# A change to a kernel

A Trainium2 kernel in Tile. Each change is traced through the code before it is run; then its result is given, and at the end why.

## The inputs

From the reference program:

~~~python
D_MODEL = 1024
BATCH = 1
SEQ = 512
DEPTH = 1
ATTN_HEADS = D_MODEL // 256
ATTN_HEAD_DIM = 64
ATTN_V_DIM = 2 * ATTN_HEAD_DIM
ATTN_QK_WIDTH = ATTN_HEADS * 2 * ATTN_HEAD_DIM
ATTN_V_WIDTH = ATTN_HEADS * ATTN_V_DIM
Q_BLOCK = 128
NEG_INF = -1e30
REL_BUCKETS = 32
REL_MAX_DISTANCE = 128
SSM_GROUP_CH = 16
SSM_WIDTH = D_MODEL // 2
SSM_GROUPS = SSM_WIDTH // SSM_GROUP_CH
SSM_STATE = 64
SSM_DT_MIN = 1e-3
SSM_DT_MAX = 1e-1
SSM_EIG_MAX_RE = -1e-4
N_BRANCHES = 2
SPLIT_Q = ATTN_QK_WIDTH
SPLIT_K = SPLIT_Q + ATTN_QK_WIDTH
SPLIT_V = SPLIT_K + ATTN_V_WIDTH
SPLIT_U = SPLIT_V + SSM_WIDTH
IN_WIDTH = SPLIT_U + N_BRANCHES * D_MODEL
MOE_GROUPS = 4
MOE_EXPERTS_PER_GROUP = 8
MOE_EXPERTS = MOE_GROUPS * MOE_EXPERTS_PER_GROUP
MOE_TOP_K = 2
MOE_D_FF = D_MODEL // 2
MOE_BLOCK = 256
NORM_EPS = 1e-6
SUBLN_EPS = 1e-5
kernel_name = 'hybrid_diffattn_s5_hiermoe_block'
~~~

The reference program's inputs, by name, type and shape:

~~~text
x: float32 [1, 512, 1024]
c: float32 [1, 1024]
w_ada: float32 [1, 1024, 6144]
b_ada: float32 [1, 6144]
norm1_g: float32 [1, 1024]
w_in: float32 [1, 1024, 4096]
rel_bias: float32 [32, 4]
lambda_q1: float32 [1, 64]
lambda_k1: float32 [1, 64]
lambda_q2: float32 [1, 64]
lambda_k2: float32 [1, 64]
subln_g: float32 [1, 128]
ssm_lambda_re: float32 [1, 32, 64]
ssm_lambda_im: float32 [1, 32, 64]
ssm_log_step: float32 [1, 32]
ssm_b_re: float32 [1, 32, 64, 16]
ssm_b_im: float32 [1, 32, 64, 16]
ssm_c_re: float32 [1, 32, 16, 64]
ssm_c_im: float32 [1, 32, 16, 64]
ssm_d: float32 [1, 32, 16]
w_glu: float32 [1, 512, 1024]
w_proj_attn: float32 [1, 512, 1024]
w_proj_ssm: float32 [1, 512, 1024]
w_out: float32 [1, 1024, 1024]
norm2_g: float32 [1, 1024]
w_router_group: float32 [1, 1024, 4]
b_router_group: float32 [1, 4]
w_router_expert: float32 [1, 4, 1024, 8]
b_router_expert: float32 [1, 4, 8]
w_expert_in: float32 [1, 32, 1024, 1024]
w_expert_out: float32 [1, 32, 512, 1024]
final_g: float32 [1024]
~~~

## The kernel

This version passes the check below. Parts that the changes do not touch are left out, as marked.

~~~python
import math
from contextlib import ExitStack
import concourse.bass as bass
import concourse.tile as tile
from concourse import mybir
from concourse._compat import with_exitstack
F32 = mybir.dt.float32
F32R = mybir.dt.float32r
BF16 = mybir.dt.bfloat16
I32 = mybir.dt.int32
AF = mybir.ActivationFunctionType
OP = mybir.AluOpType
AX = mybir.AxisListType
PSUM = bass.MemoryType.PSUM
DRAM = bass.MemoryType.DRAM
T, D = 512, 1024
KC = D // 128
NT = T // 128
NE = 32
CAP = 64
H = 4
NST = 16
MAGIC = 12582912.0
TWO_PI = 2.0 * math.pi
# ... lines 25 to 28 left out
LAMBDA_INIT = 0.8 - 0.6 * math.exp(-0.3 * 0)
SUBLN_EPS = 1e-5
LN2_HI = 0.693359375
LN2_LO = math.log(2.0) - LN2_HI
NWS = 4
NWH = 4
RING = 16
FA, FB = 3, 3
GIVE = [(), (), (0, ), (1, ), (2, 3), (4, ), (5, ), (6, 7)]
COL = {"c": 0, "bada": 8, "g1": 24, "subg": 32, "lre": 33, "lim": 49, "ls": 65, "dsk": 81, "ident": 85, "sel": 213}
NCOL = 217
CST = {"iota": 0, "ustr": 512, "tri": 640, "tri4": 704, "i64": 720, "tok": 784}
NCST = 792
def _ap(t, off, pat):
    a = t[:] if not isinstance(t, bass.AP) else t
    return bass.AP(tensor=a.tensor, offset=a.offset + off, ap=pat)
@with_exitstack
def hybrid_block(ctx: ExitStack, tc: tile.TileContext, x, cols, cst, ada_a, ada_b, b_rows, bc_rows, lamv, relb,
                 onehot, units, rw, rb, bpad, cpad, w_ein, w_eout, out, dbg=None):
    nc = tc.nc
    V, S, G, TE = nc.vector, nc.scalar, nc.gpsimd, nc.tensor
    dbg = dbg or {}
    def dump(name, t):
        if name in dbg:
            nc.sync.dma_start(dbg[name], t)
    per = ctx.enter_context(tc.tile_pool(name="per", bufs=1))
    psum = ctx.enter_context(tc.tile_pool(name="psum", bufs=1, space=PSUM))
    dram = ctx.enter_context(tc.tile_pool(name="dram", bufs=1, space=DRAM))
    def bank(i, shape=(128, 512), name=None):
        return psum.tile(list(shape), F32, tag=f"b{i}", name=name or f"bank{i}")
    p1 = ExitStack()
    late = p1.enter_context(tc.tile_pool(name="late", bufs=1))
    early = p1.enter_context(tc.tile_pool(name="early", bufs=1))
    mid = p1.enter_context(tc.tile_pool(name="mid", bufs=1))
    def t1(tag, shape, dt=F32, name=None):
        pool = late if tag[:-1] == "tmp" else mid if tag[:-1] in ("BT", "CT", "sgA", "xs") else early
        return pool.tile(list(shape), dt, tag=tag, name=name or tag)
    def tt(o, a, b, op, eng=None):
        return (eng or V).tensor_tensor(o, a, b, op=op)
    def ts(o, a, s1, op0, s2=None, op1=None, eng=None):
        (eng or V).tensor_scalar(o, a, s1, s2, op0=op0, **({"op1": op1} if op1 is not None else {}))
    def stt(o, a, s, b, op0, op1, **k):
        V.scalar_tensor_tensor(o, a, s, b, op0=op0, op1=op1, **k)
    def f32(a):
        return a.bitcast(F32)
    colt = per.tile([128, NCOL], F32, name="colt")
    nc.sync.dma_start(colt, cols)
    xs = [per.tile([128, D], F32, name=f"X{i}", tag=f"X{i}") for i in range(NT)]
    for i in range(NT):
        nc.sync.dma_start(xs[i], x[i * 128:(i + 1) * 128, :])
    cstt = per.tile([128, NCST], F32, name="cstt")
# ... lines 80 to 82 left out
    def col(name, n=1, off=0):
        return colt[:, COL[name] + off:COL[name] + off + n]
    def const(name, v, dt=F32, shape=(128, 1)):
        t = per.tile(list(shape), dt, name=name)
        V.memset(t, v)
        return t
    eps6 = const("eps6", 1e-6)
    halfpi = const("halfpi", math.pi / 2)
    NU = 52
    wu, wst, gate1 = {}, {}, []
    def load(u):
        if u not in wst:
            wst[u] = late.tile([128, 1024], F32, tag="WS", bufs=NWS, name=f"ws{u}")
            nc.sync.dma_start(wst[u], units[u])
    def unit(u):
        if u in wu:
            return wu[u]
        load(u)
        st = wst[u]
        if u >= 44:
            v = st.rearrange("p (k f) -> p k f", k=2)
            tt(v, v, gate1[0][:, None, 512 * (u >= 48):512 * (u >= 48) + 512].to_broadcast([128, 2, 512]), OP.mult, eng=G)
        hi = mid.tile([128, 1024], F32R, tag="WH", bufs=NWH, name=f"wh{u}")
        lo = mid.tile([128, 1024], F32R, tag="WL", bufs=NWH, name=f"wl{u}")
        S.activation(hi, st, AF.Copy)
        tt(lo, st, f32(hi), OP.subtract)
        wu[u] = [(hi[:, 512 * q:512 * q + 512], lo[:, 512 * q:512 * q + 512]) for q in range(2)]
        return wu[u]
    def ahead(u):
        for v in range(u, min(u + 2, NU)):
            unit(v)
    def blk(b, n=1):
        if b % 8 == 0:
            ahead(b // 8)
        hi, lo = unit(b // 8)[(b % 8) // 4]
        o = 128 * (b % 4)
        return hi[:, o:o + 128 * n], lo[:, o:o + 128 * n]
    def mm3(o, w, xx, start, stop, w_first=True):
        wh, wl = w
        xh, xl = xx
        prs = ((wh, xh), (wh, xl), (wl, xh))
        for i, (a, b) in enumerate(prs):
            if not w_first:
                a, b = b, a
            TE.matmul(o, a, b, start=start and i == 0, stop=stop and i == 2)
    def mm3x(o, st, mv, start, stop):
        (sh, sl), (mh, ml) = st, mv
        for i, (a, b) in enumerate(((sh, mh), (sh, ml), (sl, mh))):
            TE.matmul(o, a, b, start=start and i == 0, stop=stop and i == 2)
    cact = early.tile([128, KC], F32, name="cact")
    S.activation(cact, col("c", 8), AF.Silu)
    c32 = early.tile([128, KC, 32], F32, name="c32")
    V.tensor_copy(c32, cact[:, :, None].to_broadcast([128, KC, 32]))
    def sl(t, i):
        return t[:, i]
    def pair(shape=(128, 2, 512), name="pair"):
        return psum.tile(list(shape), F32, tag="b23", name=name)
    def two(i, name):
        if i == 0:
            return [bank(0, name=name), bank(1, name=name)]
        t = pair(name=name)
        return [t[:, 0], t[:, 1]]
    prm = early.tile([128, 32, NST], F32, name="prm")
    names = ("lr", "st", "mag", "ang", "k", "r", "ar", "sn", "cs", "are", "aim", "fh", "fl", "f2h", "f2l", "den", "nr",
             "cor", "coi", "t0", "t1", "mag2", "a2r", "a2i", "er", "ei", "nei")
    P_ = {n: prm[:, i] for i, n in enumerate(names)}
    lre, lim, lst = col("lre", NST), col("lim", NST), col("ls", NST)
    ki = early.tile([128, NST], I32, name="ki")
    def exp_(o, v, k, r):
        ts(r, v, -87.0, OP.max, 88.0, OP.min)
        ts(k, r, 1.0 / math.log(2.0), OP.mult, MAGIC, OP.add)
        ts(k, k, -MAGIC, OP.add)
        stt(r, k, -LN2_HI, r, OP.mult, OP.add)
        stt(r, k, -LN2_LO, r, OP.mult, OP.add)
        ts(o, r, 1.0 / 5040, OP.mult)
        for f in (720, 120, 24, 6, 2, 1):
            stt(o, o, 1.0 / f, r, OP.add, OP.mult)
        ts(ki, k, 127.0, OP.add)
        ts(ki, ki, 23, OP.logical_shift_left)
        stt(o, o, 1.0, ki.bitcast(F32), OP.add, OP.mult)
    def params_a():
        p = P_
        ts(p["lr"], lre, -1e-4, OP.min)
        exp_(p["st"], lst, p["k"], p["t1"])
        tt(p["t0"], p["lr"], p["st"], OP.mult)
        exp_(p["mag"], p["t0"], p["k"], p["t1"])
        tt(p["ang"], lim, p["st"], OP.mult)
# ... lines 170 to 212 left out
    def w32(a):
        return a[:, :, None].to_broadcast([128, NST, 32])
    def v32(a):
        return a.rearrange("p (t h) -> p t h", h=32)
    def rsqrt(o, v, tmp):
        ts(o.bitcast(I32), v.bitcast(I32), -0.5, OP.mult, 1597463007.0, OP.add)
        for _ in range(3):
            stt(tmp, o, -0.5, v, OP.mult, OP.mult)
            tt(tmp, tmp, o, OP.mult)
            stt(o, tmp, 1.5, o, OP.add, OP.mult)
    st4 = per.tile([128, 4, NT], F32, name="st4")
# ... lines 224 to 234 left out
    tx = [late.tile([128, 512], F32, tag="mag", bufs=2, name="tx") for i in range(2)]
    BT = [t1(f"BT{i}", [128, 2, 4, 128], name=f"BT{i}") for i in range(2)]
    CT = [t1(f"CT{i}", [128, 2, NST, 32], name=f"CT{i}") for i in range(2)]
    G0 = early.tile([128, 4, 32], F32, name="G0")
    def cmul(o_re, o_im, a_re, a_im, b_re, b_im, tmp):
        tt(o_re, a_re, b_re, OP.mult)
        tt(tmp, a_im, b_im, OP.mult)
        tt(o_re, o_re, tmp, OP.subtract)
        tt(o_im, a_re, b_im, OP.mult)
        tt(tmp, a_im, b_re, OP.mult)
        tt(o_im, o_im, tmp, OP.add)
    def load_bc():
        nc.sync.dma_start(bp, bpad)
        nc.sync.dma_start(CT[0].rearrange("p r t h -> p r (t h)"), cpad)
    def setup_b():
        cmul(v32(bb[0]), v32(bb[1]), w32(P_["cor"]), w32(P_["coi"]), v32(bp[:, 0]), v32(bp[:, 1]), v32(tx[0]))
        cmul(v32(abb[0]), v32(abb[1]), w32(P_["are"]), w32(P_["aim"]), v32(bb[0]), v32(bb[1]), v32(tx[0]))
    def setup_t():
        for i, e in enumerate((bb, abb)):
            for ri in range(2):
                ps = bank(6, name="bt")
                for c in range(4):
                    TE.transpose(ps[:, c * 128:(c + 1) * 128], e[ri][:, c * 128:(c + 1) * 128], ident)
                S.copy(BT[i][:, ri].rearrange("p c s -> p (c s)"), ps)
    def setup_c():
        c0, c1 = CT
        cmul(c1[:, 0], c1[:, 1], w32(P_["are"]), w32(P_["aim"]), c0[:, 0], c0[:, 1], v32(tx[1]))
        ts(c1[:, 1], c1[:, 1], -1.0, OP.mult)
        ts(c0[:, 1], c0[:, 1], -1.0, OP.mult)
        ps = bank(6, (128, 4, 32), name="g0")
        for c in range(4):
            for j in range(4):
                for ri in range(2):
                    t_ = 4 * c + j
                    TE.matmul(ps[32 * j:32 * j + 32, c], bb[ri][:, 32 * t_:32 * t_ + 32], c0[:, ri, t_], start=ri == 0,
                              stop=ri == 1, skip_group_check=True)
        S.copy(G0, ps)
    cosT, sinT, magT = [None] * 4, [None] * 4, [None] * 4
    def bT(a, c):
        return a[:, 4 * c:4 * c + 4][:, :, None].to_broadcast([128, 4, 128])
# ... lines 275 to 293 left out
    hh, hl = (per.tile([128, KC, T], F32R, tag=a, name=a) for a in ("hh", "hl"))
    def hT(k):
        return hh[:, k], hl[:, k]
    ADA_TAGS = [["sgA0", "sgA1", "xs0", "xs1"], [("k0", "k1"), ("k2", "k3"), ("v0", "v1"), ("v2", "v3")],
# ... lines 298 to 323 left out
    gsc = early.tile([128, 4, 2, 2], F32, name="gsc")
    def mod_quarter(cc):
        mv = bank(6, (128, 132), name="mv")
        for k in range(KC):
            for j in range(2):
# ... lines 329 to 332 left out
        row = early.tile([128, 128], F32, tag="mrow", name="mrow")
# ... lines 334 to 341 left out
    def xpose_x(k):
        xTp[k] = bank(7, name="xT")
        for i in range(NT):
            TE.transpose(xTp[k][:, i * 128:(i + 1) * 128], xs[i][:, k * 128:(k + 1) * 128], ident)
    def make_h(k):
        g = gsc[:, k // 2, 0, k % 2:k % 2 + 1]
        s_ = gsc[:, k // 2, 1, k % 2:k % 2 + 1]
        hf = late.tile([128, T], F32, tag="hf", bufs=2, name="hf")
        S.activation(hT(k)[0], xTp[k], AF.Identity, scale=g, bias=s_)
        S.activation(hf, xTp[k], AF.Identity, scale=g, bias=s_)
        tt(hT(k)[1], hf, f32(hT(k)[0]), OP.subtract)
    acc = two(0, "acc0") + two(1, "acc2") + [bank(m, name=f"acc{m}") for m in (4, 5)]
    def group0(k):
        for m in range(6):
            mm3(acc[m], blk(6 * k + m), hT(k), k == 0, k == KC - 1)
# ... lines 357 to 379 left out
    def q_evac(h, ps):
        qT[h] = t1(f"q{h}", [128, T])
        S.activation(qT[h], ps, AF.Copy, scale=0.125)
# ... lines 383 to 387 left out
    def abank(name="acc"):
        flip[0] ^= 1
        return bank(flip[0], name=name)
    def in_chunk(b0):
        ps = abank()
        for k in range(KC):
            mm3(ps, blk(b0 + k), hT(k), k == 0, k == KC - 1)
            tick()
        return ps
    def do_qk(m):
        ps = in_chunk(48 + 8 * m)
        if m < 2:
            q_evac(2 + m, ps)
        else:
            kT[m - 2] = t1(f"k{m - 2}", [128, T], name=f"kT{m - 2}")
            S.copy(kT[m - 2], ps)
    def do_v():
        ps = [bank(b, name="vps") for b in (0, 1, 5, 6)]
        for k in range(KC):
            xh, xl = hT(k)
            vw = blk(96 + 4 * k, 4)
            for i in range(NT):
                tk = slice(i * 128, (i + 1) * 128)
                mm3x(ps[i], (xh[:, tk], xl[:, tk]), vw, k == 0, k == KC - 1)
                tick()
        for i in range(NT):
            vt[i] = t1(f"v{i}", [128, T], name=f"vt{i}")
            S.copy(vt[i], ps[i])
    SGS = ["BT0", "BT1", "CT0", "CT1"]
    SGA = ["sgA0", "sgA1", "xs0", "xs1"]
    thA, thS = [None] * 4, [None] * 4
    def gate_steps(br, m):
        lst_, tg = ((thA, SGA[m // 2]), (thS, SGS[m // 2]))[br]
        ps = abank()
        for k in range(KC):
            mm3(ps, blk(128 + 64 * br + 8 * m + k), hT(k), k == 0, k == KC - 1)
            yield
        if m % 2 == 0:
            lst_[m // 2] = t1(tg, [128, 2, T], name=f"th{br}{m}")
        S.activation(lst_[m // 2][:, m % 2], ps, AF.Tanh, scale=0.5)
    ygh, ygl = [None] * 4, [None] * 4
    def sh4(a, jj):
        return a[:, 2 * jj:2 * jj + 2, None].to_broadcast([128, 2, 2, 128])
# ... lines 431 to 450 left out
    def ssm_mag(c):
        mg = late.tile([128, 4, 128], F32, tag="mag", bufs=2, name="mag")
        V.tensor_copy(mg, bT(P_["mag2"], c))
        V.memset(mg[:, :, 0:1], 0.0)
        return mg
    def ssm_scan(c, zz, mg, a):
# ... lines 457 to 460 left out
        if a:
            it = early.tile([128, 4, 4], F32, tag="inj", bufs=2, name="inj")
# ... lines 463 to 469 left out
    def ssm_back(c, zz, x_, jj):
        m12 = t1("tmp0", [128, 2, 2, 2, 128], name="m12")
        m34 = t1("tmp1", [128, 2, 2, 2, 128], name="m34")
        cs, sn = sh4(cosT[c], jj), sh4(sinT[c], jj)
        r4, i4 = (z[:, :, 2 * jj:2 * jj + 2].rearrange("p a j b -> p j a b") for z in zz)
        tt(m12[:, 0], r4, cs, OP.mult)
        tt(m12[:, 1], i4, sn, OP.mult)
        tt(m34[:, 0], i4, cs, OP.mult)
        tt(m34[:, 1], r4, sn, OP.mult)
        for o, m, op in ((x_[0], m12, OP.subtract), (x_[1], m34, OP.add)):
            tt(o[:, 2 * jj:2 * jj + 2, 1:257].rearrange("p j (a b) -> p j a b", a=2), m[:, 0], m[:, 1], op)
    def ssm_states():
        x_ = [t1(f"xs{i}", [128, 4, 257], name="xri"[0:1] + "ri"[i]) for i in range(2)]
        for t in x_:
            V.memset(t[:, :, 0:1], 0.0)
        return x_
    def ssm_y(c, x_):
        yp = bank(4, (128, 2, 256), "yp")
        for ri in range(2):
            for j in range(4):
# ... lines 490 to 499 left out
        f = late.tile([128, T], F32, tag="hf", bufs=2, name="yf")
# ... lines 501 to 508 left out
    def ztiles(c):
        o = 2 * (c % 2)
        return [per.tile([128, 2, 4, 128], F32, tag=f"X{o + i}", name=f"z{i}") for i in range(2)]
# ... lines 512 to 547 left out
    mrd = dram.tile([4, D], F32, name="mrd")
    mvb = {}
    AD_TAGS = ["sgA0", "sgA1", "AD0"]
    def ada_unit(i):
        r, k = i // 8, i % 8
        if k == 0:
            mvb[r] = bank(7, (128, 256), name="mvb")
        st = t1(AD_TAGS[i % 3], [128, 1024], name="adaw")
        nc.sync.dma_start(st, ada_b[i])
# ... lines 557 to 559 left out
        if k == 7:
            mr = early.tile([128, 256], F32, tag="mr", name="mr")
# ... lines 562 to 564 left out
    oht = late.tile([33, 640], F32, tag="WS", bufs=NWS, name="oht")
    rbt = early.tile([33, H], F32, name="rbt")
    nc.sync.dma_start(oht, onehot)
    nc.sync.dma_start(rbt, relb)
    lamt = early.tile([128, 4, 64], F32, name="lamt")
    nc.sync.dma_start(lamt, _ap(lamv, 0, [[0, 128], [64, 4], [1, 64]]))
    tv = late.tile([4, 640], F32, tag="WS", bufs=NWS, name="tv")
    for j in range(2):
        ps = bank(5 + j, (4, 320), "tvp")
        TE.matmul(ps, rbt, oht[:, 320 * j:320 * j + 320], start=True, stop=True)
        S.copy(tv[:, 320 * j:320 * j + 320], ps)
    tvd = dram.tile([4, 640], F32, name="tvd")
    nc.sync.dma_start(tvd, tv)
    bsd = dram.tile([H, 128, T], F32, name="bsd")
    nc.sync.dma_start(bsd, _ap(tvd, 127, [[640, H], [-1, 128], [1, T]]))
    Bt = {}
    def bias_load(h):
        Bt[h] = t1(f"sin{h}", [128, T], name=f"B{h}")
        nc.sync.dma_start(Bt[h], bsd[h])
    lmt = per.tile([128, 8], F32, name="lmt")
# ... lines 585 to 593 left out
    NSTEP, NSSM, NADA = 112, 30, 84
    steps = ssm_steps()
    done = [0]
    def tick():
        n = done[0]
        done[0] += 1
        if n >= NSTEP:
            return
        if (n + 1) * NSSM // NSTEP > n * NSSM // NSTEP:
            next(steps, None)
        if n < NADA and (n + 1) * 32 // NADA > n * 32 // NADA:
            ada_unit(n * 32 // NADA)
    for m in range(6):
# ... lines 607 to 613 left out
    def attn_scores(h, qb):
        if qb == 0:
            r0s[h] = early.tile([128, 5 * NT], F32, tag="r0", bufs=2, name="r0")
        n = 128 * (qb + 1)
        pp = pps[h, qb] = per.tile([128, 2, T], F32, tag=f"X{qb}", name="pp")
        sm = early.tile([128, 8], F32, tag="sm", bufs=4, name="sm")
        ps = two(1, "sc")
# ... lines 621 to 632 left out
    def attn_turn(h, qb):
        tp = bank(7, (128, 4, 128), "wtp")
        for kb in range(qb + 1):
            TE.transpose(tp[:, kb], pps[h, qb][:, 0, 128 * kb:128 * kb + 128], ident)
        wTs[h, qb] = t1(f"tmp{qb % 2}", [128, NT, 128], name="wT")
        S.copy(wTs[h, qb][:, :qb + 1], tp[:, :qb + 1])
    def attn_values(h, qb):
        if qb == 0:
            pvs[h] = bank(4 + h % 2, (128, NT, 128), "pv")
            ofs[h] = late.tile([128, NT, 128], F32, tag="mag", bufs=2, name="of")
        r0 = r0s[h]
        for kb in range(qb + 1):
            TE.matmul(pvs[h][:, qb], wTs[h, qb][:, kb], vt[kb][:, 128 * h:128 * h + 128], start=kb == 0, stop=kb == qb)
        S.activation(ofs[h][:, qb], pvs[h][:, qb], AF.Copy, scale=sms[h, qb][:, 6:7])
        V.tensor_tensor_reduce(scr2, ofs[h][:, qb], ofs[h][:, qb], 1.0, 0.0, OP.mult, OP.add, r0[:, 4 + qb:5 + qb])
    def attn_norm(h):
        r0 = r0s[h]
        ts(r0[:, 4:8], r0[:, 4:8], 1.0 / 128, OP.mult, SUBLN_EPS, OP.add)
        rsqrt(r0[:, 8:12], r0[:, 4:8], r0[:, 12:16])
        for qb in range(NT):
            ts(ofs[h][:, qb], ofs[h][:, qb], r0[:, 8 + qb:9 + qb], OP.mult)
    def attn_out(h):
        tp = bank(6, (128, NT, 128), "otp")
        for qb in range(NT):
            TE.transpose(tp[:, qb], ofs[h][:, qb], ident)
        f = late.tile([128, T], F32, tag="hf", bufs=2, name="of")
        yah[h] = t1(f"q{h}", [128, T], F32R, name=f"yah{h}")
        yal[h] = t1(f"k{h}", [128, T], F32R, name=f"yal{h}")
        tpf = tp.rearrange("p a b -> p (a b)")
        S.activation(yah[h], tpf, AF.Copy, scale=g08)
        ts(f, tpf, g08, OP.mult)
        dump(f"o{h}", f)
        tt(yal[h], f, f32(yah[h]), OP.subtract)
    ysh, ysl = [None] * 4, [None] * 4
    def fill_steps():
# ... lines 668 to 670 left out
        for i in range(4):
            pl, pg = two(i % 2, "plg")
            for o, ps in ((0, pg), (4, pl)):
# ... lines 674 to 676 left out
                if ps is pg:
                    th = late.tile([128, T], F32, tag="mag", bufs=2, name="thg")
                    S.activation(th, pg, AF.Tanh, scale=0.5)
            f = late.tile([128, T], F32, tag="hf", bufs=2, name="ysf")
# ... lines 681 to 687 left out
    def fill(n):
        for _ in range(n):
            next(fills, None)
    scr2 = early.tile([128, 128], F32, name="scr2")
    seq = [(h, qb) for h in range(H) for qb in range(NT)]
    NA = len(seq)
    with tc.manual_schedule(engines={mybir.EngineType.PE}):
        for t in range(NA + 3):
# ... lines 696 to 705 left out
            if 1 <= t < NA + 1:
                attn_turn(*seq[t - 1])
            if t >= 4 and t % 4 == 2:
                attn_out(t // 4 - 1)
            fill(FB)
        for _ in fills:
            pass
    xs = [per.tile([128, D], F32, name=f"x1_{i}", tag=f"X{i}") for i in range(NT)]
# ... lines 714 to 717 left out
    sh2 = [late.tile([128, T], F32, tag="mag", bufs=2, name=f"sh2{i}") for i in range(2)]
    gate2 = per.tile([128, D], F32, name="gate2")
    g2row = late.tile([128, D], F32, tag="WS", bufs=NWS, name="g2row")
# ... lines 721 to 727 left out
    mh, ml = (per.tile([128, NT, D], F32R, tag=a, name=b) for a, b in (("hh", "mh"), ("hl", "ml")))
# ... lines 729 to 736 left out
            a = t1(f"u{m % 2}", [128, T], name="ma")
            b = t1(f"u{2 + m % 2}", [128, T], name="mb")
            m2 = t1(f"cos{m % 4}", [128, T], name="m2")
            stt(a, thA[i][:, m % 2], 1.0, pA, OP.add, OP.mult)
            stt(b, thS[i][:, m % 2], 1.0, pS, OP.add, OP.mult)
            stt(m2, b, 0.5, a, OP.mult, OP.add)
            dump(f"m2_{m}", m2)
            m2s.append(m2)
        for j in range(2):
            cs = slice(256 * i + 128 * j, 256 * i + 128 * j + 128)
            v = m2s[j].rearrange("p (i t) -> p i t", t=128)
            S.activation(mh[:, :, cs], v, AF.Copy, scale=0.5)
            stt(ml[:, :, cs], v, 0.5, f32(mh[:, :, cs]), OP.mult, OP.subtract)
    rwt = late.tile([128, KC, 36], F32, name="rwt")
    nc.sync.dma_start(rwt, rw)
    crow = late.tile([128, 36], F32, name="crow")
    nc.sync.dma_start(crow, _ap(rb, 0, [[0, 128], [1, 36]]))
    ubf = late.tile([128, 128], BF16, name="ubf")
    V.tensor_copy(ubf, cstt[:, CST["ustr"]:CST["ustr"] + 128])
    obf = per.tile([128, 128], BF16, name="obf")
    V.memset(obf, 1.0)
    Msum = [per.tile([128, NE], BF16, name=f"Ms{i}") for i in range(NT)]
    Rm = per.tile([128, NT, NE], F32, name="Rm")
    Cw = per.tile([128, NT, NE], F32, name="Cw")
    cwt = per.tile([128, NT, NE // 2, 6], F32R, name="cwt")
    nx = per.tile([128, NT, 8], F32, name="nx")
    La = per.tile([128, NT, 36], F32, name="La")
    rk32 = per.tile([128, NT, 4, 8], F32, name="rk32")
    oga = per.tile([128, NT, 4], F32, name="oga")
    zz = per.tile([128, 8, NT], F32, name="zz")
    e4 = per.tile([128, NT, 4], F32, name="e4")
    o1, o2 = (per.tile([128, NT, 32], F32, name=a) for a in ("o1", "o2"))
    Ma = per.tile([128, NT, 4, 8], BF16, name="Ma")
    Ma2 = Ma.rearrange("p t g e -> p t (g e)")
    tri8 = cstt[:, CST["tri"]:CST["tri"] + 64].rearrange("p (i j) -> p i j", j=8)
    tri4 = cstt[:, CST["tri4"]:CST["tri4"] + 16].rearrange("p (i j) -> p i j", j=4)
    h2h, h2l, xg_ = ([None] * NT for _ in range(3))
    def n_(i, j):
        return nx[:, i, j:j + 1]
    def inv_norm(i, s_):
        v, y, t = n_(i, 4), n_(i, 5), n_(i, 6)
        S.activation(t, s_, AF.Sqrt, bias=eps6, scale=1.0 / D)
        ts(v, s_, 1.0 / D, OP.mult, 1e-6, OP.add)
        V.reciprocal(y, t)
        stt(t, y, -0.5, v, OP.mult, OP.mult)
        tt(t, t, y, OP.mult)
        stt(n_(i, 7), t, 1.5, y, OP.add, OP.mult)
        return n_(i, 7)
    def rank_of(rk, v, n, g, tri):
        sh_ = [128, g, n, n]
        gt = late.tile(sh_, BF16, tag=f"gt{n}", name="gt")
        eq = late.tile(sh_, BF16, tag=f"eq{n}", name="eq")
        vj, vi = v[:, :, None, :].to_broadcast(sh_), v[:, :, :, None].to_broadcast(sh_)
        tt(gt, vj, vi, OP.is_gt)
        tt(eq, vj, vi, OP.is_equal)
        tt(eq, eq, tri[:, None].to_broadcast(sh_), OP.mult)
        tt(gt, gt, eq, OP.add)
        V.tensor_reduce(rk, gt, axis=AX.X, op=OP.add)
    def x1_part(i, c0, n, ps):
        cs = slice(c0, c0 + n)
        tt(xs[i][:, cs], xs[i][:, cs], ps, OP.add)
        if c0 == 0:
            xg_[i] = late.tile([128, D], F32, tag="WS", bufs=NWS, name="xg")
        tt(xg_[i][:, cs], xs[i][:, cs], g2s[:, cs], OP.mult, eng=V if c0 else G)
        S.activation(ps, xs[i][:, cs], AF.Square, accum_out=n_(i, 1 if c0 else 0))
        if c0:
            tt(n_(i, 0), n_(i, 0), n_(i, 1), OP.add)
        if c0 + n == D:
            dump(f"x1_{i}", xs[i])
            inv_norm(i, n_(i, 0))
    def mtile(k, i):
        ks = slice(128 * k, 128 * k + 128)
        return mh[:, i, ks], ml[:, i, ks]
    turned, nturn, last = {}, [0], [None]
    def turn(src_, key):
        nturn[0] ^= 1
        tp = bank(7, (128, 4, 128), "h2tp") if nturn[0] else pair((128, 8, 128), "h2tp")
        n = src_.shape[1] // 128
        for k in range(n):
            TE.transpose(tp[:, k], src_[:, 128 * k:128 * k + 128], ident)
        turned[key] = late.tile([128, 4, 128], F32, tag="hf", bufs=2, name="h2T")
        S.copy(turned[key][:, :n], tp[:, :n])
    def logits(lp, key, c0, n):
        for k in range(n // 128):
            TE.matmul(lp, turned[key][:, k], rwt[:, c0 // 128 + k], start=k == 0, stop=k == n // 128 - 1,
                      skip_group_check=True)
    P0 = per.tile([128, NT, 2, CAP], F32R, name="P0")
    lp4 = bank(6, (128, NT + 1, 72), "lp4")
    lps = [lp4[:, i, :36] for i in range(NT + 1)]
    def stage_t(i, c0=0, n=T):
        turn(xg_[i][:, c0:c0 + n], (i, c0))
    def stage_l(i, c0=0, n=T):
        logits(lps[i], (i, c0), c0, n)
        L = La[:, i]
        if c0 == 0:
            V.tensor_copy(L, lps[i])
            return
        tt(L, L, lps[i], OP.add)
        if c0 + n < D:
            return
        stt(L, L, n_(i, 7), crow, OP.mult, OP.add)
        dump(f"lg{i}", L)
        rank_of(rk32[:, i], L[:, 4:36].rearrange("p (g e) -> p g e", e=8), 8, 4, tri8)
        rk4 = late.tile([128, 1, 4], F32, tag="rk4", name="rk4")
        rank_of(rk4, L[:, None, 0:4], 4, 1, tri4)
        ts(oga[:, i], rk4[:, 0], 0.0, OP.is_equal)
        stt(Ma[:, i], rk32[:, i], 2.0, oga[:, i][:, :, None].to_broadcast([128, 4, 8]), OP.is_lt, OP.mult)
    def stage_h(i):
        h2f = xg_[i]
        h2h[i], h2l[i] = mh[:, i], ml[:, i]
        for q in range(2):
            cs = slice(512 * q, 512 * q + 512)
            stt(h2f[:, cs], h2f[:, cs], n_(i, 7), sh2[q], OP.mult, OP.add)
        for q in range(2):
            cs = slice(512 * q, 512 * q + 512)
            S.copy(h2h[i][:, cs], h2f[:, cs])
            tt(h2l[i][:, cs], h2f[:, cs], f32(h2h[i][:, cs]), OP.subtract, eng=G)
    def stage_r(i):
        M = Ma[:, i].rearrange("p g e -> p (g e)")
        rp = lp4[:, i, 36:68]
        TE.matmul(rp, ubf, M, start=True, stop=i == 0, skip_group_check=True)
        if i:
            TE.matmul(rp, obf, Msum[i - 1], start=False, stop=True, skip_group_check=True)
        stt(Rm[:, i], M, -1000.0, rp, OP.mult, OP.add)
        last[0] = tt(P0[:, i], i64[:, None, :].to_broadcast([128, 2, CAP]), Rm[:, i, 0:2, None].to_broadcast([128, 2, CAP]),
           OP.is_equal)
        if i:
            tt(Msum[i], Msum[i - 1], M, OP.add)
        else:
            V.tensor_copy(Msum[i], M)
    def xg_mm(xg, P, i):
        l = P[:, i].rearrange("p a b -> p (a b)")
        for q in range(2):
            for w, hx in enumerate((h2h, h2l)):
                TE.matmul(xg[q], l, hx[i][:, 512 * q:512 * q + 512], start=i == 0 and w == 0, stop=i == NT - 1 and w == 1)
    def weights():
        lg = La[:, :, 0:4]
        def z3(j, n):
            return zz[:, j][:, :, None].to_broadcast([128, NT, n])
        V.tensor_reduce(zz[:, 0], lg, axis=AX.X, op=OP.max)
        tt(e4, lg, z3(0, 4), OP.subtract)
        S.activation(e4, e4, AF.Exp)
        V.tensor_reduce(zz[:, 1], e4, axis=AX.X, op=OP.add)
        ogb = oga[:, :, :, None].to_broadcast([128, NT, 4, 8])
        stt(o1.rearrange("p t (g e) -> p t g e", e=8), rk32, 0.0, ogb, OP.is_equal, OP.mult)
        tt(o2, Ma2, o1, OP.subtract)
        for j, o in ((0, o1), (1, o2)):
            tt(Cw, La[:, :, 4:36], o, OP.mult)
            V.tensor_reduce(zz[:, 2 + j], Cw, axis=AX.X, op=OP.add)
        tt(zz[:, 4], zz[:, 3], zz[:, 2], OP.subtract)
        S.activation(zz[:, 4], zz[:, 4], AF.Exp)
        stt(zz[:, 5], zz[:, 4], 1.0, zz[:, 1], OP.add, OP.mult)
        V.reciprocal(zz[:, 6], zz[:, 5])
        tt(zz[:, 7], zz[:, 6], zz[:, 4], OP.mult)
        tt(o1, o1, z3(6, 32), OP.mult)
        tt(o2, o2, z3(7, 32), OP.mult)
        tt(Cw, o1, o2, OP.add)
        c4 = Cw.rearrange("p t (q e) -> p t q e", e=2)
        hi = cwt[:, :, :, 0:4:2]
        V.tensor_copy(hi, c4)
        tt(cwt[:, :, :, 1:4:2], c4, f32(hi), OP.subtract)
        V.tensor_copy(cwt[:, :, :, 4:6], cstt[:, CST["tok"]:CST["tok"] + 2 * NT].rearrange("p (t b) -> p t b", b=2)[
            :, :, None, :].to_broadcast([128, NT, NE // 2, 2]))
        cnt = bank(6, (128, NE), "cnt")
        TE.matmul(cnt, obf, Msum[NT - 1], start=True, stop=True)
        V.tensor_reduce(cf, cnt, axis=AX.X, op=OP.max)
        V.tensor_copy(ci, cf)
    cf = per.tile([128, 1], F32, name="cf")
    ci = per.tile([128, 1], I32, name="ci")
    for q in range(2):
        turn(sh2[q], q)
        logits(lps[NT], q, T * q, T)
        tt(crow, crow, lps[NT], OP.add)
    def stage_x(i):
        xg_mm(xg0, P0, i)
    t_, l_, r_, h_, x_ = stage_t, stage_l, stage_r, stage_h, stage_x
    beside = {(0, 4): [(t_, 0)], (0, 6): [(t_, 1)],
              (1, 0): [(l_, 0)], (1, 1): [(t_, 2)], (1, 2): [(l_, 1), (t_, 0, T)], (1, 4): [(t_, 3)],
              (1, 5): [(l_, 2), (l_, 0, T), (h_, 0)], (1, 7): [(l_, 3)],
              (2, 2): [(t_, 1, T)], (2, 4): [(r_, 0)], (2, 5): [(l_, 1, T), (h_, 1)],
              (3, 2): [(x_, 0)], (3, 4): [(t_, 2, T)], (3, 7): [(r_, 1)], (3, 10): [(l_, 2, T), (h_, 2)],
              (3, 12): [(t_, 3, T, 256)],
              (3, 15): [(x_, 1), (l_, 3, T, 256), (t_, 3, 768, 256), (r_, 2), (l_, 3, 768, 256), (h_, 3), (x_, 2), (r_, 3),
                        (x_, 3)]}
    with tc.manual_schedule(engines={mybir.EngineType.PE}):
        po = two(0, "po") + two(1, "po")
        for k in range(KC):
            if k % 2 == 0:
                ahead(44 + k // 2)
            for i in range(NT):
                mm3x(po[i], mtile(k, i), unit(44 + k // 2)[k % 2], k == 0, k == KC - 1)
        for u in range(48, 52):
            unit(u)
        for i in range(NT):
            x1_part(i, 0, T, po[i])
        for i in range(NT):
            ps = bank((5, 0, 1, 0)[i], name="po2")
            n = T if i < 3 else 256
            for s_ in range(KC * T // n):
                k, c0 = s_ % KC, n * (s_ // KC)
                mm3x(ps[:, c0:c0 + n], mtile(k, i), [w[:, c0:c0 + n] for w in unit(48 + k // 2)[k % 2]], k == 0, k == KC - 1)
                if k == KC - 1:
                    x1_part(i, T + c0, n, ps[:, c0:c0 + n])
                for f, *a in beside.get((i, s_), ()):
                    f(*a)
            if i == 0:
                xg0 = [bank(4 + q, name="xg") for q in range(2)]
    dump("Rm", Rm)
    p1.close()
    p2 = ctx.enter_context(tc.tile_pool(name="p2", bufs=1, reuse_waits="tile"))
    p2r = ctx.enter_context(tc.tile_pool(name="p2r", bufs=1, reuse_waits="tile"))
    NP = NE // 2
    ring = {}
    nring = [0]
    def slot(name):
        nring[0] += 1
        return p2r.tile([128, 2, D], F32, tag=f"r{nring[0] % RING}", name=name)
    def fetch(p):
        if p >= NP or p in ring:
            return
        r = []
        for q in range(6):
            for e in range(2):
                t = slot(f"w{p}_{q}_{e}")
                src_ = w_ein[2 * p + e, 256 * q:256 * q + 256] if q < 4 else w_eout[2 * p + e, 256 * (q - 4):256 * (q - 3)]
                nc.sync.dma_start(t, src_.rearrange("(k p) f -> p k f", p=128))
                r.append(t)
        ring[p] = r
    disp = {}
    def xpose(dst, src_, n, b):
        for q in range(0, n, 4):
            tp = bank(b + (q // 4) % 2, (128, 4, 128), "xtp")
            for k in range(4):
                TE.transpose(tp[:, k], src_[:, 128 * (q + k):128 * (q + k) + 128], ident)
            (S.copy if q else V.tensor_copy)(dst[:, q:q + 4], tp)
    def chosen(p):
        if p == 0:
            return P0
        P = p2.tile([128, NT, 2, CAP], F32R, tag="P", name="P")
        tt(P, i64[:, None, None, :].to_broadcast([128, NT, 2, CAP]),
           Rm[:, :, 2 * p:2 * p + 2, None].to_broadcast([128, NT, 2, CAP]), OP.is_equal)
        return P
    def rows_out(xg):
        xsb = p2.tile([128, D], F32, tag="xsb", name="xsb")
        for q in range(2):
            (S.copy if q else V.tensor_copy)(xsb[:, 512 * q:512 * q + 512], xg[q])
        return xsb
    def rows_turn(xsb):
        xT = p2.tile([128, KC, 128], F32, tag="xT", bufs=2, name="xT")
        xpose(xT, xsb, KC, 6)
        return xT
    def places(p, P):
        ix = bank(6, (128, 6), "ix")
        for i in range(NT):
            TE.matmul(ix, P[:, i].rearrange("p a b -> p (a b)"), cwt[:, i, p], start=i == 0, stop=i == NT - 1)
        ws = p2.tile([128, 8], F32, tag="ws", bufs=3, name="ws")
        V.tensor_copy(ws[:, 0:6], ix)
        for e in range(2):
            r = slice(64 * e, 64 * e + 64)
            tt(ws[r, 6:7], ws[r, 2 * e:2 * e + 1], ws[r, 2 * e + 1:2 * e + 2], OP.add)
        ts(ws[:, 7:8], ws[:, 4:5], -1.0, OP.add)
        PT = p2.tile([128, T], F32R, tag="PT", bufs=2, name="PT")
        ts(PT, iota, ws[:, 7:8], OP.is_equal)
        disp[p] = (None, ws, PT)
    def act(hid):
        a = p2.tile([128, 512], F32, tag="yf", bufs=2, name="sa")
        S.activation(a, hid[0], AF.Silu)
        tt(a, a, hid[1], OP.mult)
        return a
    def act_turn(a):
        hT_ = p2.tile([128, 4, 128], F32, tag="hT", name="hT")
        xpose(hT_, a, 4, 7)
        return hT_
    def weigh(p, yb):
        ys = []
        for q in range(2):
            yf = p2.tile([128, 512], F32, tag="yf", bufs=2, name="yf")
            stt(yf, yb[q], disp[p][1][:, 6:7], gate2[:, 512 * q:512 * q + 512], OP.mult, OP.mult)
            yh = p2.tile([128, 512], F32R, tag="yh", bufs=2, name="yh")
            if p < NP - 1:
                yl = p2.tile([128, 512], F32R, tag="yl", name="yl")
            else:
                yl = p2r.tile([128, 2, D], F32R, tag=f"r{q}", name="yl")[:, 0, :512]
            S.copy(yh, yf)
            tt(yl, yf, f32(yh), OP.subtract)
            ys.append((yh, yl))
        return ys
    def give(p, ys, i, q, b):
        cs = slice(512 * q, 512 * q + 512)
        ps = bank(b, name="cb")
        for w in range(2):
            TE.matmul(ps, disp[p][2][:, 128 * i:128 * i + 128], ys[q][w], start=w == 0, stop=w == 1)
        tt(xs[i][:, cs], xs[i][:, cs], ps, OP.add)
    def overflow():
        cov = p2.tile([128, NT, NE], F32, tag="P", name="cov")
        ts(cov, Rm, CAP - 1000.0, OP.is_ge)
        tt(cov, cov, Cw, OP.mult)
        covd = dram.tile([NE, 128, NT], F32, name="covd")
        for i in range(NT):
            nc.sync.dma_start(covd[:, :, i].rearrange("e p -> p e"), cov[:, i])
        with tc.For_i(0, NE) as e:
            cv = p2.tile([128, NT], F32, tag="cv", name="cv")
            nc.sync.dma_start(cv, covd[bass.ds(e, 1)].rearrange("e p t -> p (e t)"))
            for i in range(NT):
                xsb = p2.tile([128, D], F32, tag="xsb", name="oxs")
                tt(xsb, f32(h2h[i]), f32(h2l[i]), OP.add)
                xT = p2.tile([128, KC, 128], F32, tag="xT", bufs=2, name="oxT")
                xpose(xT, xsb, KC, 6)
                hid = [bank(q, name="ohid") for q in range(2)]
                for kq in range(4):
                    w = slot("ow")
                    nc.sync.dma_start(w, w_ein[bass.ds(e, 1), 256 * kq:256 * kq + 256].rearrange("e (k p) f -> p (e k) f", p=128))
                    for kk in range(2):
                        k = 2 * kq + kk
                        for q in range(2):
                            TE.matmul(hid[q], xT[:, k], w[:, kk, 512 * q:512 * q + 512], start=k == 0, stop=k == KC - 1)
                hT_ = act_turn(act(hid))
                yb = [bank(4 + q, name="oyb") for q in range(2)]
                for fq in range(2):
                    w = slot("ow")
                    nc.sync.dma_start(w, w_eout[bass.ds(e, 1), 256 * fq:256 * fq + 256].rearrange("e (k p) f -> p (e k) f", p=128))
                    for kk in range(2):
                        f = 2 * fq + kk
                        for q in range(2):
                            TE.matmul(yb[q], hT_[:, f], w[:, kk, 512 * q:512 * q + 512], start=f == 0, stop=f == 3)
                for q in range(2):
                    cs = slice(512 * q, 512 * q + 512)
                    yf = p2.tile([128, 512], F32, tag="yf", bufs=2, name="oyf")
                    stt(yf, yb[q], cv[:, i:i + 1], gate2[:, cs], OP.mult, OP.mult)
                    tt(xs[i][:, cs], xs[i][:, cs], yf, OP.add)
    p2r.tile([128, 2, D], F32, tag="r0", name="low")
    ctx.enter_context(tc.manual_schedule(engines={mybir.EngineType.SP, mybir.EngineType.PE}))
    fetch(0)
    fetch(1)
    xT = rows_turn(rows_out(xg0))
    P = P0
    ys = pend = None
    for p in range(NP):
        fetch(p)
        fetch(p + 1)
        if p:
            ys = weigh(p - 1, yb)
        hid = [bank(q, name="hid") for q in range(2)]
        for k in range(KC):
            for q in range(2):
                for e in range(2):
                    TE.matmul(hid[q][64 * e:64 * e + 64], xT[:, k, 64 * e:64 * e + 64],
                              ring[p][2 * (k // 2) + e][:, k % 2, 512 * q:512 * q + 512], start=k == 0, stop=k == KC - 1,
                              skip_group_check=True)
            if p:
                for n in GIVE[k]:
                    give(p - 1, ys, n % 4, n // 4, 4 + n % 2)
        a = act(hid)
        if p == 0:
            with tc.issue_after(last[0].ins):
                weights()
            places(0, P0)
        if p + 1 < NP:
            P = chosen(p + 1)
            xg = [bank(4 + q, name="xg") for q in range(2)]
            for i in range(NT):
                if i == 2:
                    hT_ = act_turn(a)
                xg_mm(xg, P, i)
            places(p + 1, P)
            xsb = rows_out(xg)
        else:
            hT_ = act_turn(a)
        yb = two(1, "yb")
        for f in range(4):
            for q in range(2):
                for e in range(2):
                    TE.matmul(yb[q][64 * e:64 * e + 64], hT_[:, f, 64 * e:64 * e + 64],
                              ring[p][8 + 2 * (f // 2) + e][:, f % 2, 512 * q:512 * q + 512], start=f == 0, stop=f == 3,
                              skip_group_check=True)
            if f == 0 and p + 1 < NP:
                xT = rows_turn(xsb)
    ov = nc.values_load(ci[0:1, 0:1], min_val=0, max_val=2 * T)
    with tc.If(ov > CAP):
        overflow()
    fg = slot("fg")[:, 0]
    nc.sync.dma_start(fg, _ap(bc_rows, D, [[0, 128], [1, D]]))
    def finish(i):
        fo = slot("fo")
        S.activation(fo[:, 1], xs[i], AF.Square, accum_out=n_(i, 2))
        r_ = inv_norm(i, n_(i, 2))
        stt(fo[:, 0], xs[i], r_, fg, OP.mult, OP.mult)
        nc.sync.dma_start(out[128 * i:128 * i + 128, :], fo[:, 0])
    ys = weigh(NP - 1, yb)
    for i in range(NT):
        for q in range(2):
            give(NP - 1, ys, i, q, (0, 1, 4, 5, 6, 7)[(2 * i + q) % 6])
        finish(i)
_INS = []
def _layout(inputs):
    import numpy as np
    g = {k: np.asarray(v) for k, v in inputs.items()}
    f = np.float32
    L = {}
    L["x"] = g["x"][0]
    wa = g["w_ada"][0].reshape(KC, 128, 6, 4, 256)
    ba = g["b_ada"][0].reshape(6, D)
    def colv(v):
        return v.reshape(-1, 128).T
    def states(v):
        return v.reshape(NST, 2, 64).transpose(1, 2, 0).reshape(128, NST)
# ... lines 1143 to 1153 left out
    L["cst"] = np.concatenate([
        np.tile(iot, (128, 1)), np.triu(np.ones((128, 128), f), 1),
        np.tile(np.tril(np.ones((8, 8), f), -1).reshape(1, 64), (128, 1)),
        np.tile(np.tril(np.ones((4, 4), f), -1).reshape(1, 16), (128, 1)), np.tile(iot[:64] - 1000, (128, 1)), tok], 1)
# ... lines 1158 to 1176 left out
    def kblocks(m):
        return [m[:, :, 128 * j:128 * j + 128].transpose(0, 1, 2) for j in range(m.shape[2] // 128)]
# ... lines 1179 to 1183 left out
    def bym(mat):
        for m in range(mat.shape[2] // 128):
            for kc in range(mat.shape[0]):
                blocks.append(mat[kc, :, 128 * m:128 * m + 128])
# ... lines 1188 to 1226 left out
def kernel(**inputs):
    import numpy as np
    import concourse.bacc as bacc
    from concourse.bass_utils import run_bass_kernel_spmd
    arrays = _layout(inputs)
    nc = bacc.Bacc("TRN2", target_bir_lowering=False, num_devices=1, dynamic_dma_scratch_size=1024)
    args = [nc.dram_tensor(k, a.shape, mybir.dt.from_np(a.dtype), kind="ExternalInput").ap() for k, a in arrays.items()]
    o = nc.dram_tensor("out", (T, D), F32, kind="ExternalOutput").ap()
    with tile.TileContext(nc, schedule_with_timeline_sim=True) as tc:
        hybrid_block(tc, *args, o)
    r = run_bass_kernel_spmd(nc, [arrays], core_ids=[0])
    return r.results[0]["out"].reshape(1, T, D)
~~~

## The check

Each version is built for the chip and then run in the instruction-level simulator with its race detector on. The run must end, and the outputs must be finite and agree with the reference within bounds. A version can fail by a data race, a semaphore race, a deadlock, NaN or inf, wrong values, a read of memory that it has not written, or a refusal by the build. The simulator fills memory that was never written with NaN and refuses most reads of bytes that still belong to an earlier tile. Tile gives a tile its slot at its first write; tiles of one tag take their slots in the order in which the code first writes them, while other ready work may be reordered; a deadlock over slots is found when the kernel is built.

## Change 1, to the kernel above

~~~diff
--- before.py
+++ after.py
@@ -934,6 +934,8 @@
             n = T if i < 3 else 256
             for s_ in range(KC * T // n):
                 k, c0 = s_ % KC, n * (s_ // KC)
+                if c0 and k == 0:
+                    ps = bank(1, name="po2")
                 mm3x(ps[:, c0:c0 + n], mtile(k, i), [w[:, c0:c0 + n] for w in unit(48 + k // 2)[k % 2]], k == 0, k == KC - 1)
                 if k == KC - 1:
                     x1_part(i, T + c0, n, ps[:, c0:c0 + n])
~~~

### Trace

1. One hunk, in the `po2` loop. When `c0 and k == 0`, `ps` is rebound to a new PSUM tile `bank(1, name="po2")`: tag `b1`, shape [128, 512] F32, pool `psum` with `bufs=1`. It touches tags `b0` and `b1` and the slices `ps[:, c0:c0 + n]`. No instruction is added or removed.

2. When does the branch fire? For i = 0, 1, 2, `n = T = 512` and `range(8 * 512 // 512)` gives s_ = 0..7, so `c0 = 512 * (s_ // 8) = 0` and it never fires. For i = 3, `n = 256` and s_ = 0..15. Trips s_ = 0..7 have c0 = 0 and use `bank((5, 0, 1, 0)[3])`, tag `b0`. At s_ = 8, k = 0 and c0 = 256, so the branch fires once. Trips s_ = 8..15 write `ps[:, 256:512]` of the new `b1` tile. The next use of `ps` in this scope does not arise, since i = 3 is the last trip.

3. Who writes the new tile before it is read? At s_ = 8, `mm3x(..., k == 0, ...)` issues the first matmul with `start=True` on columns 256..511, all 128 partitions. The following 23 matmuls accumulate on the same columns, the last with `stop=True` at s_ = 15. The Trainium skill's page "PSUM — Partial Sum Buffer" states that such a first matmul clears the written-bits of its bank and overwrites its own output. The sum therefore starts clean.

4. Readers: `x1_part(3, 768, 256, ps[:, 256:512])` runs `tt(xs[i][:, cs], xs[i][:, cs], ps, OP.add)` with cs = 768:1024, then `S.activation(ps, xs[i][:, cs], AF.Square, ...)` writes the same slice. Both touch only columns 256..511, which step 3 wrote. Columns 0..255 of the new tile are never written and never read.

5. The old `b0` tile: s_ = 0..7 write columns 0..255, and `x1_part(3, 512, 256, ps[:, 0:256])` reads them at s_ = 7, before the rebinding. Columns 256..511 now stay unwritten. The `beside` functions receive only `*a`, never `ps`, so nothing reads that half.

6. Is the single `b1` slot free? The holders in write order are `po[1]` from `two(0, "po")`, last used in `x1_part(1, 0, T, po[1])`; the `po2` of i = 2; the new tile; then `hid[1]` of p = 0. The i = 2 tile is last accessed by the `tt` and the Square in `x1_part(2, 512, 512, ...)` at (2, 7). Both come earlier in the code than the new first write at (3, 8).

7. Could the wait for that release close a cycle under `manual_schedule` on PE? The `tt` needs the i = 2 matmuls. The Square needs that `tt`. All PE work among these is issued before (3, 8), so the release depends on no PE instruction behind the waiting matmul. Neither instruction allocates a tile, because `xg_[i]` is made only `if c0 == 0`, which here means the x1 column offset, and 512 is passed.

8. Do the `beside` calls between (2, 7) and (3, 15) use `b1`? `turn` uses `bank(7)` or `pair` (tag `b23`), `logits` and `stage_r` use `lp4` in `b6`, and `stage_x` uses `xg0` in `b4` and `b5`. None names `b1`. The new tile is its only holder over s_ = 8..15.

9. Bank conflicts: each tile is one whole bank, 512 × 4 = 2048 bytes per partition. The matmuls at s_ = 8..15 now write `b1` while VectorE and ScalarE may still work on `b0` columns 0..255, which is a different bank. On `b1`, the matmuls follow the release of the i = 2 tile. The `tt` follows the matmuls by read-after-write, and the Square follows the `tt` through `xs[3][:, 768:1024]`. The same skill page warns that two engines in one bank and quadrant collide even on disjoint columns; here every pair on `b1` is ordered.

10. Downstream: `hid = [bank(q, name="hid") for q in range(2)]` takes `b1` after the Square at (3, 15). That Square needs only PE work issued earlier. The `hid` group opens with `start=k == 0` on each 64-partition half, so leftover bits do not matter.

11. Space and legality: tag `b1` already exists at this size, so PSUM use stays at b0, b1, b23 (two banks), b4, b5, b6 and b7, eight banks. The matmul output has 256 columns inside one bank. The operands of `mm3x` and `x1_part` keep their engines, memories and shapes, and the arithmetic is unchanged.

12. No fault is found in reads, ordering, slots or values. The riskiest new access is the first matmul at (3, 8) into the reused `b1` slot. It is closed by `S.activation(ps, xs[i][:, cs], AF.Square, ...)` of i = 2, the last access of the previous holder, which precedes it in the code, and by `start=True` at `k == 0`. The forecast is a pass.

Verdict before the run: it passes the check (chance of passing: 95 in 100).

### Result

The version passed the check.

## Why change 1 passed

A near version read memory that it had not written, or went out of bounds:

~~~text
RuntimeError: Attempt to read data for psum tensor po2_3820 (id: 145) accessed memory that's potentially conflicting with
  - po2_3816 (line 58, id: 144)
~~~

From that version to this one:

~~~diff
--- before.py
+++ after.py
@@ -935,5 +935,5 @@
             for s_ in range(KC * T // n):
                 k, c0 = s_ % KC, n * (s_ // KC)
-                if c0:
+                if c0 and k == 0:
                     ps = bank(1, name="po2")
                 mm3x(ps[:, c0:c0 + n], mtile(k, i), [w[:, c0:c0 + n] for w in unit(48 + k // 2)[k % 2]], k == 0, k == KC - 1)
~~~

The weak place is the rebinding of `ps` inside the accumulation over k for i = 3. The group on columns 256..511 runs over s_ = 8..15 and must stay in one tile. The guard `k == 0` in `if c0 and k == 0:` keeps it so. One `b1` tile is made at s_ = 8, its first matmul carries `start=True`, the other 23 add into the same tile, and `x1_part` reads columns 256..511 of that tile only.

The near version's `if c0:` makes a new `po2` tile on each of the 8 trips. Tag `b1` has `bufs=1`, so all share one slot. From s_ = 9 (k = 1) on, the first matmul into a fresh tile has `start` false. The Trainium skill's page "PSUM — Partial Sum Buffer" states that such a matmul adds where the written-bit is set, so it takes up bytes written under the previous tile's name. The check refuses most reads of bytes that still belong to an earlier tile, this one among them, and the message reports that: `po2_3820` (id 145) against `po2_3816` (id 144). The pair is likely the tiles of s_ = 9 and s_ = 8; the message gives no trips. Behaviour on a chip: not run.

The trace in hindsight. The forecast was right. Steps 2 and 3 decided it: the branch fires once, at s_ = 8, and the new tile's first matmul has `start=True`, with 23 of the 8 × 3 = 24 matmuls accumulating in the same tile. The near version lacks the `k == 0` in that branch's guard, so its branch fires on all 8 trips. The last step ranked reuse of the `b1` slot as the riskiest access; the near version's run points instead to an accumulation crossing tiles, which step 3 had closed. The pass settles, for the build and the simulator, the slot and cycle doubts of steps 6, 7 and 10. No step rested on left-out lines.

To carry over. When a change allocates a PSUM tile inside a loop that accumulates over k, run the trips and check that the tile is made once per group and that its first matmul carries `start=True`.
